# A change to a kernel

A Trainium2 kernel in raw Bass. Each change is traced through the code before it is run; then its result is given, and at the end why.

## The inputs

From the reference program:

~~~python
D_MODEL = 1024
BATCH = 1
SEQ = 256
DEPTH = 1
A_HEADS = 8
A_HEAD_DIM = 64
A_WIDTH = A_HEADS * A_HEAD_DIM
MOBA_BLOCK = 256
MOBA_TOPK = 3
MOBA_Q_CHUNK = 32
B_HEADS = 8
B_NOPE = 64
B_ROPE = 32
B_V = 64
B_WIDTH = B_HEADS * B_V
Q_LORA = 256
KV_LORA = 128
MLA_Q_BLOCK = 128
PEER_HEADS = 8
PEER_NKEYS = 128
PEER_EXPERTS = PEER_NKEYS * PEER_NKEYS
PEER_HALF = 128
PEER_QDIM = 2 * PEER_HALF
PEER_TOPK = 16
PEER_TOKEN_CHUNK = 128
ROPE_THETA = 10000.0
RMS_EPS = 1e-6
IN_WIDTHS = (A_WIDTH, A_WIDTH, A_WIDTH, Q_LORA, KV_LORA, B_ROPE, D_MODEL, D_MODEL)
IN_TOTAL = 3 * A_WIDTH + Q_LORA + KV_LORA + B_ROPE + 2 * D_MODEL
DEPTH_2 = 2
PLE_DIM = 256
N_EVEN = (DEPTH_2 + 1) // 2
N_ODD = DEPTH_2 // 2
A_WIDTH_2 = D_MODEL // 2
A_GROUPS = 4
A_GROUP_DIM = A_WIDTH_2 // A_GROUPS
A_CHUNK = 128
B_HEADS_2 = 4
B_HEAD_DIM = (D_MODEL // 2) // B_HEADS_2
B_WIDTH_2 = B_HEADS_2 * B_HEAD_DIM
B_CONV = 4
B_CHUNK = 64
C_HEADS = 8
C_HEAD_DIM = D_MODEL // (2 * C_HEADS)
Q_BLOCK = 128
def setup_inputs(seed=0):
    out = dict(first_inputs(seed))
    for name, value in second_inputs(seed + 1).items():
        if name != "x":
            out[name + "_2"] = value
    return out
def setup_inputs(seed=0):
    import zlib
    import numpy as np
    out = dict(_drawn_inputs(seed))
    spreads = {}
    factors = {'mix_norm_g': 7.725,
     'q_norm_g': 8.0,
     'kv_norm_g': 8.0,
     'ffn_norm_g': 26.08,
     'gmlp_v_gain_2': 3.643,
     'gdn_a_log_2': 3.092,
     'attn_q_gain_2': 2.991,
     'attn_k_gain_2': 3.301,
     'diff_lambda_2': 5.582,
     'ln_ple_2': 5.002}
    for name, (base, spread) in spreads.items():
        noise = np.random.default_rng([zlib.crc32(name.encode()), seed]).standard_normal(out[name].shape)
        drawn = base * np.exp(spread * noise) if base else spread * noise
        out[name] = __import__('jax').numpy.asarray(drawn.astype(out[name].dtype))
    for name, factor in factors.items():
        out[name] = (out[name] * factor).astype(out[name].dtype)
    return out
~~~

## The kernel

This version passes the check below. Parts that the changes do not touch are left out, as marked.

~~~python
from contextlib import ExitStack
import math
import numpy as np
import concourse.bass as bass
from concourse import mybir
F32 = mybir.dt.float32
F32R = mybir.dt.float32r
BF16 = mybir.dt.bfloat16
U32 = mybir.dt.uint32
I32 = mybir.dt.int32
ACT = mybir.ActivationFunctionType
ALU = mybir.AluOpType
AX_X = mybir.AxisListType.X
P = 128
SEQ, D = 256, 1024
NT = SEQ // P
KD = D // P
NEG = -1e30
LOWEST = -3.0e38
EPS = 1e-6
A_H, A_DH = 8, 64
B_H, B_NOPE, B_ROPE, B_V = 8, 64, 32, 64
B_DK = B_NOPE + B_ROPE
Q_LORA, KV_LORA = 256, 128
VC_W = 512 + Q_LORA + KV_LORA + B_ROPE
PE_H, NKEYS, TOPK = 8, 128, 16
G_H, G_DK, G_CH = 4, 128, 64
M_G = 4
C_H, C_DH = 8, 64
# ... lines 30 to 33 left out
LAM_INIT = 0.8 - 0.6 * math.exp(-0.3)
RING = 4
# ... lines 36 to 39 left out
R_START, R_QUERY, R_LAST, R_EVEN, R_MLP, R_PLE, R_ODD = 0, 1, 2, 3, (4, 7), (5, 8), 6
# ... lines 41 to 49 left out
R_KG = R_QG + 64
R_SG = R_KG + 64
R_LAM = R_SG + 128
R_ALOG = R_LAM + 256
R_DT = R_ALOG + 4
# ... lines 55 to 60 stand in the diff
        first[name] = len(plan)
        plan.extend((src, "row", k, c0, width) for k in blocks)
    def cols(name, src, blocks):
        first[name] = len(plan)
# ... lines 65 to 78 left out
    rows("v", "expert_v", range(NKEYS), 0, D)
    rows("zba", "w_in_e", range(KD), 2560, 520)
    cols("qkv_e", "w_qkv_e", range(12))
    rows("uv", "w_in_e", range(KD), 0, 1024)
# ... lines 83 to 91 stand in the diff
                plan.append((f"w_mlp1_{layer}", "col", f, 0, D))
            if f:
                plan.append((f"w_mlp2_{layer}", "row", f - 1, 0, D))
        rows(f"ple{layer}", f"w_ple_{layer}", range(PLE // P), 0, D)
        rows(f"gate{layer}", f"w_gate_{layer}", range(KD), 0, D)
# ... lines 97 to 103 stand in the diff
STEPS = SEQ // QUAD
LOOPED = HALF - 4
MLP_SKIP = 3
MLP_ROUNDS = (D_FF // P - 2) // 2
# ... lines 108 to 128 left out
def share(semaphore, signals):
    base, shared = 0, {}
    for name, count in signals:
        shared[name] = (semaphore, base)
        base += count
    return shared
SHARED = {
    **share("acc_read_dve", [("ev_" + g, 2 if g == "kvup" else 4) for g in (
        "qk", "vc", "qup", "kvup", "br_a", "br_b", "wout", "v", "out_e", "mlp0", "ple0",
        "v1", "out_o", "mlp1", "ple1")]),
    **share("raw_qk1", [("raw_q1", 4), ("raw_k1", 4)]),
    **share("acc_read_act", [("ev_ga", 4), ("ev_gb", 4), ("ev_zba", 2), ("ev_uv", 4), ("ev_gate0", 4),
# ... lines 141 to 151 stand in the diff
                          ("kbe", 1), ("o_ss", 2),
                          ("lam_exp", 1), ("qk_root", 2), ("o1_ss", 4)]),
    **share("small_dve", [("angles", 1), ("rope_a", 1), ("cn", 1), ("cT", 3), ("rope_q", 1),
# ... lines 155 to 161 stand in the diff
    **share("small_pe", [("gcT", 2), ("gcrow", 2), ("mix", 2)]),
}
def program(nc, ins, out):
    ctx = ExitStack()
    with ctx:
# ... lines 167 to 170 left out
        def sem(name):
            name = SHARED.get(name, (name, 0))[0]
            if name not in sems:
                sems[name] = ctx.enter_context(nc.semaphore(name))
            return sems[name]
        def upto(name, value):
            return value + SHARED.get(name, (name, 0))[1]
        KB = 1024
        BIG, HT, MISC = 48 * KB, 176 * KB, 192 * KB
        w_raw = at("w_raw", 0, [P, RING, 1024])
        w_hi = at("w_hi", 16 * KB, [P, RING, 1024], F32R)
        w_lo = at("w_lo", 32 * KB, [P, RING, 1024], F32R)
        hT_hi = at("hT_hi", HT, [P, KD, SEQ], F32R)
        hT_lo = at("hT_lo", HT + 8 * KB, [P, KD, SEQ], F32R)
# ... lines 185 to 190 left out
        ident = small("ident", [P, P])
# ... lines 192 to 208 left out
        causal1 = at("causal1", HOT2 + 2 * KB, [P, 3 * P])
# ... lines 210 to 215 left out
        rstd = small("rstd", [P, 2])
# ... lines 217 to 224 left out
        stat = small("stat", [P, 64])
        sq16 = small("sq16", [P, 16])
# ... lines 227 to 230 left out
        mx1 = small("mx1", [P, 16, 2])
        sum1 = small("sum1", [P, 16, 2])
# ... lines 233 to 238 left out
        X = big("X", 120, [P, NT, D])
# ... lines 240 to 242 left out
        VC = big("VC", 8, [P, NT, VC_W])
# ... lines 244 to 249 left out
        QB = big("QB", 48, [P, NT, B_H, B_DK])
# ... lines 251 to 286 left out
        rows = big("rows", 0, [P, R_ALL])
# ... lines 288 to 307 left out
        aT = big("aT", 101, [P, NT, G_H, P])
# ... lines 309 to 330 left out
        Q1 = big("Q1", 9, [P, NT, D])
        K1 = big("K1", 17, [P, NT, D])
        V1 = big("V1", 25, [P, NT, D])
        QKT = big("QKT", 33, [P, 16, SEQ])
        ALIBI = big("ALIBI", 49, [P, C_H, 3 * P])
        S1 = big("S1", 61, [P, 2, 3 * P])
        PR1 = big("PR1", 64, [P, 4, 3 * P])
        PT1 = big("PT1", 70, [P, 2, 3 * P])
        O1 = big("O1", 73, [P, NT, D])
        SQ = big("SQ", 81, [P, NT, D])
# ... lines 341 to 351 left out
        acc = [ctx.enter_context(nc.psum_tensor(f"acc{i}", [P, 512], F32)) for i in range(4)]
        col = [ctx.enter_context(nc.psum_tensor(f"col{i}", [P, 512], F32)) for i in range(2)]
        mb = [ctx.enter_context(nc.psum_tensor(f"mb{i}", [P, 512], F32)) for i in range(2)]
# ... lines 355 to 364 left out
        def have_rstd(eng, which, t=NT - 1):
            eng.wait_ge(sem("rstd"), NT * which + t + 1)
        iota_ps = acc[0][:, 0:P]
        first_ps = acc[0][:, P:P + SEQ]
        index_ps = acc[1]
# ... lines 370 to 375 stand in the diff
        sp_a, sp_e, sp_u, sp_l, sp_low, sp_sum = (mb[1][:, 8 * i:8 * i + 8] for i in range(6))
        block = ctx.enter_context(nc.Block())
        def src_of(j):
            name, kind, b, c0, width = PLAN[j]
# ... lines 380 to 400 left out
        def acc_full(eng, g, bank):
            if bank < 3:
                eng.wait_ge(sem("acc_full"), 3 * GROUPS.index(g) + bank + 1)
            else:
                used(eng, last_of[g])
        def used(eng, j, i=0):
            eng.wait_ge(sem(f"used{j % RING}"), upto(f"used{j % RING}", j // RING + i + 1))
        @block.sync
        def _(sp):
            sp.dma_start(X[:, 0, :], x_dram[:, 0, :]).then_inc(sem("x0_in"), 16)
            sp.dma_start(cols[:, :], ins["cols"]).then_inc(sem("cols_in"), 16)
            def load(j, src=None, i=0):
# ... lines 413 to 421 left out
                sp.dma_start(dst, src_of(j) if src is None else src).then_inc(sem(f"raw{s}"), 16)
            j = 0
            while j < len(PLAN):
# ... lines 425 to 428 left out
                if j == FIRST["query"] + 8:
                    sp.wait_ge(sem("ev_wout"), upto("ev_wout", 4))
                    sp.dma_start(x_spill, X[:, :, :]).then_inc(sem("x_spilled"), 16)
# ... lines 432 to 459 left out
        def _(pe):
            mm = nc.tensor.matmul
            def chunk_in(j, i=0):
                pe.wait_ge(sem(f"hi{j % RING}"), upto(f"hi{j % RING}", j // RING + i + 1))
                pe.wait_ge(sem(f"lo{j % RING}"), upto(f"lo{j % RING}", j // RING + i + 1))
# ... lines 465 to 483 left out
            def row_group(g, freed, hi=None, lo=None, blocks=None, norm=None, before=None,
                          stream=None):
                j0 = FIRST[g]
                hi = hi or (lambda k: lambda t: hT_hi[:, k, t * P:(t + 1) * P])
                lo = lo or (lambda k: lambda t: hT_lo[:, k, t * P:(t + 1) * P])
                count = last_of[g] - j0 + 1
                for k in range(count):
                    b = k if blocks is None else blocks[k]
                    if norm is not None:
                        block_in(norm, k)
                    if stream and b % 2 == 0:
                        pe.wait_ge(sem(stream + "_E"), upto(stream + "_E", b // 2 + 1))
                    if before and k in before[::2]:
                        before[before.index(k) + 1]()
                    row_chunk(j0 + k, 0, hi(b), lo(b), k == 0, k == count - 1, freed)
# ... lines 499 to 528 left out
            def fills(name, banks, n0=0):
                for b, parts in enumerate(banks):
                    if b + n0 >= 2:
                        pe.wait_ge(sem(name + "_E"), upto(name + "_E", b + n0 - 1))
                    for c, src in parts:
                        rows_, n = src.shape[1], src.shape[0]
                        m = pe.transpose(mb[b % 2][0:rows_, c:c + n], src, ident[:, :])
                    m.then_inc(sem(name + "_T"), 1)
            pe.wait_ge(sem("ident"), 2)
# ... lines 538 to 550 left out
                pe.wait_ge(sem("qa_E"), upto("qa_E", 4))
# ... lines 552 to 567 left out
                    pe.wait_ge(sem("masked"), u - 1)
# ... lines 569 to 586 left out
                pe.wait_ge(sem("pT_E"), upto("pT_E", u + 1))
# ... lines 588 to 765 left out
            pe.wait_ge(sem("tok_E"), upto("tok_E", 6))
# ... lines 767 to 789 left out
                    x.then_inc(sem("fT_T"), 1)
            pe.wait_ge(sem("fT_E"), upto("fT_E", 4))
            pe.wait_ge(sem("fT_A"), upto("fT_A", 4))
# ... lines 793 to 834 left out
            pe.wait_ge(sem("oc_E"), upto("oc_E", 2))
# ... lines 836 to 862 left out
            for k in range(KD // 2, KD):
                if k % 2 == 0:
                    pe.wait_ge(sem("oc_E"), upto("oc_E", k // 2 + 1))
# ... lines 866 to 900 left out
                row_group(f"gate{layer}", f"ev_ple{layer}", norm=turn)
            raw_T(T_MLP[0], "ev_out_e")
            mlp(0, "ev_out_e")
            gated_projection(0)
# ... lines 905 to 917 stand in the diff
                h, r = w // 2, slice(C_DH * (w % 2), C_DH * (w % 2) + C_DH)
                q, k = QKT[r, h, :], QKT[r, C_H + h, :]
                mm(col[w % 2][:, 0:P], q[:, 0:P], k[:, 0:P], start=True, stop=True)
# ... lines 921 to 946 stand in the diff
        @block.scalar
        def _(act):
            f = nc.scalar.activation
            counts = {}
            def then(ins, name):
                counts[name] = counts.get(name, 0) + 1
                ins.then_inc(sem(name), 1)
                act.wait_ge(sem(name), upto(name, counts[name]))
            def split(j, i=0):
                s = j % RING
                act.wait_ge(sem(f"raw{s}"), upto(f"raw{s}", (j // RING + 1 + i) * 16))
# ... lines 958 to 960 left out
                f(w_hi[:, s, 0:w], w_raw[:, s, 0:w], ACT.Copy).then_inc(sem(f"hi{s}"), 1)
            done = [0]
            def split_to(j):
                while done[0] < min(j, len(PLAN)):
                    split(done[0])
                    done[0] += 1
            def row_squares(name, rows_):
                for t in rows_:
                    for h in range(2):
                        act.wait_ge(sem(name), upto(name, 2 * t + h + 1))
                        c = slice(h * 512, (h + 1) * 512)
                        f(junk[:, t, c], X[:, t, c], ACT.Square, scale=D ** -0.5,
                          accum_out=ss[:, t, h:h + 1]).then_inc(sem("ss"), 1)
            def turned(turn, dst=hT_hi, first=None):
                for k in range(KD):
                    if k % 2 == 0:
                        act.wait_ge(sem("xnT"), 4 * turn + k // 2 + 1)
                    f(dst[:, k, :], banks_of(turn)[k // 2][:, (k % 2) * SEQ:(k % 2 + 1) * SEQ],
                      ACT.Copy, scale=gain_of(turn, k)).then_inc(sem("hT_hi"), 1)
                    if first and k == 1:
                        first()
            def evacuate(g, dst, func, ev, which):
                have_rstd(act, which)
                for t in range(NT):
                    for n in range(2):
                        acc_full(act, g, 2 * t + n)
                        o = dst(t, n)
                        f(o, acc[2 * t + n][:, 0:o.shape[1]], func,
                          scale=rstd[:, t:t + 1]).then_inc(sem(ev), 1)
            halves = lambda m: lambda t, n: m[:, t, n * 512:(n + 1) * 512]
            def stream_hi(name, fills=range(4)):
                for b in fills:
                    act.wait_ge(sem(name + "_T"), upto(name + "_T", b + 1))
                    f(hT_hi[:, 2 * b:2 * b + 2, :].rearrange("p k s -> p (k s)"), mb[b % 2][:, :],
                      ACT.Copy).then_inc(sem(name + "_H"), 1)
            act.wait_ge(sem("eps"), 1)
            nc.scalar.dma_start(X[:, 1, :], x_dram[:, 1, :]).then_inc(sem("x1_in"), 16)
# ... lines 998 to 1000 left out
            for t in range(NT):
                act.wait_ge(sem("x1_in" if t else "x0_in"), 16)
                for h in range(2):
                    c = slice(h * 512, (h + 1) * 512)
                    f(junk[:, t, c], X[:, t, c], ACT.Square, scale=D ** -0.5,
                      accum_out=ss[:, t, h:h + 1]).then_inc(sem("ss"), 1)
# ... lines 1007 to 1011 left out
            for t in range(NT):
                then(f(junk[:, 0, 0:Q_LORA], VC[:, t, 512:512 + Q_LORA], ACT.Square,
                       accum_out=stat[:, t:t + 1]), "css")
                then(f(junk[:, 0, 0:KV_LORA], VC[:, t, 768:768 + KV_LORA], ACT.Square,
                       accum_out=stat[:, 2 + t:3 + t]), "css")
# ... lines 1017 to 1024 left out
                  ACT.Copy).then_inc(sem("qa_E"), 1)
# ... lines 1026 to 1028 left out
            def copy_probs(u, dst, full, free, n, signal):
                act.wait_ge(sem(full), upto(full, n + 1))
                if n >= 2:
                    act.wait_ge(sem(free), upto(free, n - 1))
                f(dst[:, n % 2, :], mb[n % 2][:, 0:3 * P], ACT.Copy).then_inc(sem(signal), 1)
# ... lines 1034 to 1043 left out
                act.wait_ge(sem("masked"), u + 1)
# ... lines 1045 to 1178 left out
            act.wait_ge(sem("tok_E"), upto("tok_E", 4))
# ... lines 1180 to 1223 left out
                act.wait_ge(sem("fT_T"), upto("fT_T", n + 1))
                f(fT[:, n % 4, n // 4, :, :].rearrange("p h d -> p (h d)"), mb[1][:, :],
                  ACT.Copy).then_inc(sem("fT_A"), 1)
# ... lines 1227 to 1240 left out
            for t in range(NT):
                split_to(FIRST["out_e"] + (6 if t == 0 else KD))
                act.wait_ge(sem("o_E"), 2 * t + 2)
                for h in range(G_H):
                    x = f(decA[:, t, h, :], Ot[:, t, h, :], ACT.Square, scale=G_DK ** -0.5,
                          accum_out=stat[:, 4 * t + h:4 * t + h + 1])
# ... lines 1247 to 1250 left out
            def mlp(layer):
                j0 = FIRST[f"mlp{layer}"]
                f0 = layer * D_FF // P
                def relu2(blk, j, i, s):
# ... lines 1255 to 1257 left out
                    f(H_r[:, s, :], col[s][:, 0:SEQ], ACT.Relu).then_inc(sem("relu"), 1)
                    act.wait_ge(sem("relu"), blk + 1 + f0)
                    f(H_q[:, s, :], H_r[:, s, :], ACT.Square).then_inc(sem("square"), 1)
# ... lines 1261 to 1291 left out
            def head_squares(g):
                for t in range(NT):
                    for n in range(2):
                        act.wait_ge(sem("raw_" + g), upto("raw_" + g, 2 * t + n + 1))
                        f(SQ[:, t, n * 512:(n + 1) * 512], acc[2 * t + n][:, :], ACT.Square,
                          scale=rstd[:, t:t + 1]).then_inc(sem("ev_" + g), 1)
            for m, nxt in enumerate(("k1", "v1")):
                split_to(FIRST[nxt] + 3)
                have_rstd(act, R_ODD)
# ... lines 1301 to 1338 stand in the diff
            mlp(1)
            gated_projection(1)
            split_to(len(PLAN))
        @block.gpsimd
        def _(pool):
            g = nc.gpsimd
            counts = {}
            def then(ins, name):
                counts[name] = counts.get(name, 0) + 1
                ins.then_inc(sem(name), 1)
                pool.wait_ge(sem(name), upto(name, counts[name]))
            g.memset(epsc[:, :], EPS).then_inc(sem("eps"), 1)
# ... lines 1351 to 1362 left out
            def rest(j, i=0):
                s = j % RING
                pool.wait_ge(sem(f"hi{s}"), upto(f"hi{s}", j // RING + 1 + i))
# ... lines 1366 to 1368 left out
                g.tensor_tensor(w_lo[:, s, 0:w], w_raw[:, s, 0:w], w_hi[:, s, 0:w].bitcast(F32),
                                ALU.subtract).then_inc(sem(f"lo{s}"), 1)
# ... lines 1371 to 1413 left out
                        sem("rstd"), 1)
# ... lines 1415 to 1423 left out
                pool.wait_ge(sem("tok_E"), upto("tok_E", 6))
# ... lines 1425 to 1456 left out
            while j < len(PLAN):
                if j in norm_at:
                    row_rstd()
                if j == FIRST["zba"] + 3:
                    have_rstd(pool, R_LAST)
                    g.tensor_scalar(r12, rstd[:, :], 1.0, None, ALU.mult).then_inc(sem("r1_kept"), 1)
                if j == FIRST["zba"] + 5:
# ... lines 1464 to 1466 left out
                    g.tensor_tensor(r12, r12, rstd[:, :], ALU.mult).then_inc(sem("r12"), 1)
                for layer in range(2):
                    if j == FIRST[f"ple{layer}"]:
                        row_rstd()
                        have_rstd(pool, R_MLP[layer])
                        g.tensor_tensor(rsq, rstd[:, :], rstd[:, :], ALU.mult).then_inc(
# ... lines 1473 to 1483 left out
                if j == FIRST["out_e"]:
                    pool.wait_ge(sem("l2_ss"), upto("l2_ss", 1))
                    then(g.tensor_scalar(sq16[:, :], sq16[:, :], EPS, None, ALU.add), "pool")
                    g.tensor_tensor(sq16[:, :], sq16[:, :], minus_half[:, :], ALU.pow).then_inc(
# ... lines 1488 to 1500 stand in the diff
                    r = stat[:, 4 * t:4 * t + 4]
                    pool.wait_ge(sem("o_ss"), upto("o_ss", t + 1))
                    then(g.tensor_scalar(r, r, EPS, None, ALU.add), "pool")
                    g.tensor_tensor(r, r, minus_half[:, 0:4], ALU.pow).then_inc(sem("o_r"), 1)
# ... lines 1505 to 1507 left out
        def _(dve):
            v = nc.vector
            counts = {}
            def then(ins, name="dve"):
                counts[name] = counts.get(name, 0) + 1
                ins.then_inc(sem(name), 1)
                dve.wait_ge(sem(name), upto(name, counts[name]))
            def go(ins, name="dve"):
                counts[name] = counts.get(name, 0) + 1
                ins.then_inc(sem(name), 1)
# ... lines 1518 to 1526 left out
            def turned(turn, hi=hT_hi, lo=hT_lo, first=None):
                for k in range(KD):
                    if k % 2 == 0:
                        dve.wait_ge(sem("hT_hi"), KD * turn + k + 2)
                    v.scalar_tensor_tensor(
# ... lines 1532 to 1534 left out
                        op0=ALU.mult, op1=ALU.subtract).then_inc(sem("hT"), 1)
                    if first and k == 1:
                        first()
            def stream_T(name, fills=range(4)):
                for b in fills:
                    dve.wait_ge(sem(name + "_H"), upto(name + "_H", b + 1))
                    k = slice(2 * b, 2 * b + 2)
                    v.tensor_tensor(hT_lo[:, k, :].rearrange("p k s -> p (k s)"), mb[b % 2][:, :],
                                    hT_hi[:, k, :].bitcast(F32).rearrange("p k s -> p (k s)"),
                                    ALU.subtract).then_inc(sem(name + "_E"), 1)
# ... lines 1545 to 1549 left out
            def evac(g, dst, which=None):
                if which is not None:
                    have_rstd(dve, which)
                for t, n, a in banks(g):
                    o = dst(t, n)
                    if which is None:
                        i = v.tensor_copy(o, a[:, 0:o.shape[1]])
                    else:
                        i = v.tensor_scalar(o, a[:, 0:o.shape[1]], rstd[:, t:t + 1], None, ALU.mult)
                    (then if (t, n) == (1, 1) else go)(i, "ev_" + g)
            def half(m):
                return lambda t, n: m[:, t, n * 512:(n + 1) * 512]
            def residual(g, old=X):
                for t, n, a in banks(g):
                    c = slice(n * 512, (n + 1) * 512)
                    if g.startswith("mlp"):
                        x = v.scalar_tensor_tensor(out=X[:, t, c], in0=a[:, :], scalar=rsq[:, t:t + 1],
                                                   in1=old[:, t, c], op0=ALU.mult, op1=ALU.add)
                    else:
                        x = v.tensor_tensor(X[:, t, c], a[:, :], old[:, t, c], ALU.add)
                    x.then_inc(sem("ev_" + g), 1)
            def copies(name, fill_dst):
                for b, dst in enumerate(fill_dst):
                    dve.wait_ge(sem(name + "_T"), upto(name + "_T", b + 1))
                    then(v.tensor_copy(dst, mb[b % 2][0:dst.shape[0], 0:dst.shape[1]]), name + "_E")
# ... lines 1575 to 1628 left out
            def masked(dst, src, mask, top, scale, name):
                for t, (a, b) in enumerate(((0, P), (P, 3 * P))):
                    i = v.tensor_tensor_reduce(dst[:, a:b], src[:, a:b], mask[:, a:b], 1.0, LOWEST,
                                               ALU.add, ALU.max, top[:, t:t + 1])
                    if t == 0:
                        go(i)
                then(i)
                then(v.tensor_scalar(top, top, -scale, None, ALU.mult), name)
# ... lines 1637 to 1776 left out
            dve.wait_ge(sem("pk_T"), upto("pk_T", 1))
            then(v.tensor_copy(gT[:, :], mb[0][:, 0:SEQ]))
            then(v.tensor_copy(i1T[:, :], mb[0][:, SEQ:2 * SEQ]), "pk_E")
            dve.wait_ge(sem("pk_T"), upto("pk_T", 2))
# ... lines 1781 to 1923 left out
                dve.wait_ge(sem("fT_T"), upto("fT_T", n + 1))
# ... lines 1925 to 2023 left out
            def mlp(layer):
                j0 = FIRST[f"mlp{layer}"]
                f0 = layer * D_FF // P
                def squares(blk, s):
# ... lines 2028 to 2030 left out
                    v.tensor_tensor(H_lo[:, s, :], H_q[:, s, :], H_hi[:, s, :].bitcast(F32),
                                    ALU.subtract).then_inc(sem("H"), 1)
# ... lines 2033 to 2042 left out
            def gated_projection(layer):
                turned(T_PLE[layer])
                evac(f"ple{layer}", half(G2))
                for b in range(5):
# ... lines 2047 to 2050 left out
                    if b:
                        dve.wait_ge(sem("dve"), counts["dve"] - (b < 4))
                        t, c = (b - 1) // 2, slice(((b - 1) % 2) * 512, ((b - 1) % 2 + 1) * 512)
                        v.tensor_tensor(X[:, t, c], acc[b - 1][:, :], X[:, t, c], ALU.add).then_inc(
                            sem(f"x_ple{layer}"), 1)
            turned(T_MLP[0])
            mlp(0)
            gated_projection(0)
            turned(T_ODD)
            dve.wait_ge(sem("causal"), 6)
# ... lines 2061 to 2068 stand in the diff
                then(v.tensor_tensor_reduce(SQ[:, 0, 0:64], lam[0], lam[1], 1.0, 0.0, ALU.mult,
                                            ALU.add, stat[:, n:n + 1]), "lam_dots")
            assert R_KG == R_QG + C_DH
            dve.wait_ge(sem("hT"), KD * (T_ODD + 1))
            then(v.tensor_copy(head_gain, rows[:, R_QG:R_QG + 2 * C_DH]))
            have_rstd(dve, R_ODD)
            for m, (g, src) in enumerate((("q1", Q1), ("k1", K1))):
# ... lines 2076 to 2078 left out
                x = src[:, :, :].rearrange("p t (n d) -> p (t n) d", d=C_DH)
                y = SQ[:, :, :].rearrange("p t (n d) -> p (t n) d", d=C_DH)
                dve.wait_ge(sem("ev_" + g), upto("ev_" + g, 4))
                then(v.tensor_reduce(sq32[:, :], y, AX_X, ALU.add), "qk_ss")
# ... lines 2083 to 2145 stand in the diff
def kernel(**inputs):
    import concourse.bacc as bacc
    from concourse.bass_utils import run_bass_kernel_spmd
    a = {k: np.ascontiguousarray(x) for k, x in inputs.items()}
# ... lines 2150 to 2199 left out
    ins = {k: nc.dram_tensor(f"in_{k}", x.shape, mybir.dt.from_np(x.dtype),
# ... lines 2201 to 2205 left out
~~~

## The check

Each version is built for the chip and then run in the instruction-level simulator with its race detector on. The run must end, and the outputs must be finite and agree with the reference within bounds. A version can fail by a data race, a semaphore race, a deadlock, NaN or inf, wrong values, a read of memory that it has not written, or a refusal by the build. The simulator fills memory that was never written with NaN and refuses most reads of bytes that still belong to an earlier tile. The race detector takes semaphore waits and drains, with what follows from them, as order. Queue order serves between TensorE's matmuls and transposes, except in the row-tile case below; on another engine it does not order a compute instruction's write after an earlier compute instruction's read, whatever the distance. It also counts as data races, when nothing orders them, two engines on one PSUM bank and 32-partition quadrant, reads included; two matmuls from different row tiles of one tiling mode into one bank and quadrant; and two Pool instructions in which different Q7 cores both read or both write the same 16 partitions, the cores being counted from each operand's start partition. A wait on an engine's compute instruction covers its earlier compute instructions. Most reads of SBUF or PSUM bytes last written under another tensor's name are refused, padding included.

## Change 1, to the kernel above

~~~diff
--- before.py
+++ after.py
@@ -55,6 +55,7 @@
 R_ALL = R_DT + 4
 N_FREQ = A_DH // 2 + B_ROPE // 2
 ROWS_OVER = -(-R_ALL // SEQ)
+OUT_ORDER = [(0, 0), (0, 1), (1, 0), (1, 1), (0, 2), (1, 2), (0, 3), (1, 3)]
 def chunk_plan():
     plan, first = [], {}
     def rows(name, src, blocks, c0, width):
@@ -83,9 +84,13 @@
     rows("out_e", "w_out_e", range(KD), 0, D)
     for layer in range(2):
         if layer:
-            for n, name in enumerate(("q1", "k1", "v1")):
+            for n, name in enumerate(("q1", "k1")):
                 rows(name, "w_qkv_o", range(KD), n * D, D)
-            rows("out_o", "w_out_o", range(KD), 0, D)
+            first["v1"] = len(plan)
+            plan.extend(("w_qkv_o", "pair", b, 2 * D + 512 * n, D) for n in range(2)
+                        for b in range(KD // 2))
+            first["out_o"] = len(plan)
+            plan.extend(("w_out_o", "pair", b, 512 * n, D) for n, b in OUT_ORDER)
         first[f"mlp{layer}"] = len(plan)
         for f in range(D_FF // P + 1):
             if f < D_FF // P:
@@ -97,7 +102,7 @@
     return plan, first
 PLAN, FIRST = chunk_plan()
 GROUPS = ["qk", "vc", "ga", "qup", "kvup", "br_a", "br_b", "wout", "v", "zba", "uv", "out_e",
-          "mlp0", "ple0", "gate0", "q1", "k1", "v1", "out_o", "mlp1", "ple1", "gate1"]
+          "mlp0", "ple0", "gate0", "q1", "k1", "mlp1", "ple1", "gate1"]
 U0, V0 = FIRST["u"], FIRST["v"]
 HALF = NKEYS // 2
 QUAD = 4
@@ -141,11 +146,11 @@
                              ("ev_q1", 4), ("ev_k1", 4), ("ev_gate1", 4)]),
     **share("x_gated", [("x_ple0", 4), ("x_ple1", 4)]),
     **share("filled", [("qa_T", 4), ("c_T", 2), ("pT", 16), ("y_T", 2), ("m_T", 4),
-                       ("pk_T", 2), ("tok_T", 6), ("fT_T", 8), ("oc_T", 4), ("qk1_T", 8), ("aT", 8),
-                       ("o1_T", 4)]),
+                       ("pk_T", 2), ("tok_T", 6), ("fT_T", 8), ("oc_T", 4), ("qm_T", 4), ("km_T", 4),
+                       ("aT", 8)]),
     **share("fill_read_dve", [("qb_E", 8), ("yA_E", 2), ("y_E", 2), ("m_E", 4), ("pk_E", 2),
-                              ("tok_E", 6), ("fT_E", 4), ("oc_E", 4), ("qk1_E", 8), ("o1_E", 4)]),
-    **share("fill_read_act", [("qa_E", 4), ("pT_E", 16), ("fT_A", 4), ("aT_E", 8)]),
+                              ("tok_E", 6), ("fT_E", 4), ("oc_E", 4), ("km_E", 4), ("o1_E", 4)]),
+    **share("fill_read_act", [("qa_E", 4), ("pT_E", 16), ("fT_A", 4), ("qm_E", 4)]),
     **share("stream_hi", [("yA_H", 2), ("y_H", 2), ("m_H", 4), ("oc_H", 4), ("o1_H", 4)]),
     **share("small_act", [("trig", 1), ("crms", 2), ("best_exp", 1), ("alog", 1), ("sp_exp", 1), ("beta", 1),
                           ("sp_ln", 1), ("l2_ss", 1), ("egc", 1), ("v_ss", 1), ("qd", 1),
@@ -155,7 +160,7 @@
                           ("rope_k", 1), ("rope_b", 2), ("y", 4), ("best", 1), ("picks", 1),
                           ("x_final", 4), ("sp", 2), ("g_ready", 1), ("k_map", 1),
                           ("q_map", 1), ("kb_map", 1), ("kd_factor", 1), ("y0", 1), ("oc", 2), ("lam_dots", 2),
-                          ("o1", 2)]),
+                          ("o1", 4)]),
     **share("small_pool", [("l2_r", 1), ("v_mean", 1), ("vb", 1), ("v_r", 1), ("gv", 1), ("kd", 1),
                            ("dec_q", 1), ("zg", 1), ("o_r", 2),
                            ("o1_r", 4)]),
@@ -370,6 +375,7 @@
         is_ps = acc[1]
         gelu_ps = [acc[2], acc[3]]
         ba = stat[:, 0:16].rearrange("p (t n) -> p t n", t=NT)
+        inv1 = stat[:, 8:40].rearrange("p (w t) -> p w t", t=NT)
         head_r = col[0][:, 0:32]
         head_gain = col[1][:, 0:2 * C_DH]
         sp_x, sp_d, sp_r = stat[:, 40:48], sq32[:, 0:8], sq32[:, 16:24]
@@ -905,13 +911,33 @@
             raw_T(T_ODD, "x_ple0")
             row_group("q1", "x_ple0", norm=T_ODD)
             row_group("k1", "ev_q1")
-            row_group("v1", "ev_k1")
-            pe.wait_ge(sem("qk1"), 2)
-            fills("qk1", [[(kk * SEQ + t * P, (Q1 if b < 4 else K1)[:, t, (2 * (b % 4) + kk) * P:
-                                                                 (2 * (b % 4) + kk + 1) * P])
-                           for kk in range(2) for t in range(NT)] for b in range(8)])
-            pe.wait_ge(sem("qk1_E"), upto("qk1_E", 8))
-            pe.wait_ge(sem("ev_v1"), upto("ev_v1", 4))
+            def values_w(n, k):
+                j, kk = FIRST["v1"] + 4 * n + k // 2, k % 2
+                s = j % RING
+                if kk == 0:
+                    chunk_in(j)
+                w = slice(kk * 512, kk * 512 + 512)
+                for t in range(NT):
+                    o, rows_ = acc[2 * n + t], slice(t * P, (t + 1) * P)
+                    if k == 0:
+                        pe.wait_ge(sem("ev_k1"), upto("ev_k1", 2 * n + t + 1))
+                    mm(o[:, :], hT_hi[:, k, rows_], w_hi[:, s, w], start=k == 0, stop=False)
+                    mm(o[:, :], hT_hi[:, k, rows_], w_lo[:, s, w], start=False, stop=False)
+                    m = mm(o[:, :], hT_lo[:, k, rows_], w_hi[:, s, w], start=False, stop=k == KD - 1)
+                    if k == KD - 1 and t == 0:
+                        m.then_inc(sem("v1_full"), 1)
+                if kk:
+                    m.then_inc(sem(f"used{s}"), 1)
+            def head_maps(src):
+                return [[(kk * SEQ + t * P, src[:, t, (2 * b + kk) * P:(2 * b + kk + 1) * P])
+                         for kk in range(2) for t in range(NT)] for b in range(4)]
+            for k in range(KD):
+                if k == 4:
+                    pe.wait_ge(sem("qk1"), 1)
+                    fills("qm", head_maps(Q1))
+                values_w(0, k)
+            values_w(1, 0)
+            values_w(1, 1)
             def scores1(w):
                 if w >= 2:
                     pe.wait_ge(sem("masked1"), w - 1)
@@ -921,26 +947,85 @@
                 mm(col[w % 2][:, P:3 * P], q[:, P:2 * P], k, start=True, stop=True).then_inc(
                     sem("scores1"), 1)
             def head_values1(h):
-                pe.wait_ge(sem("aT_E"), upto("aT_E", h + 1))
+                pe.wait_ge(sem("aT_E"), h + 1)
+                if h % 4 == 0:
+                    pe.wait_ge(sem("ev_v1"), upto("ev_v1", 2 + h // 2))
+                if h >= 4 and h % 2 == 0:
+                    pe.wait_ge(sem("o1"), upto("o1", h // 2 - 1))
+                c = 256 * (h % 2)
                 values(h, PT1[:, h % 2, :], lambda kt: V1[:, kt, h * P:(h + 1) * P],
-                       lambda t: acc[2 * t + h // 4][:, (h % 4) * P:(h % 4 + 1) * P], "pv1")
-            for w in range(4):
-                scores1(w)
+                       lambda t: acc[h // 2 % 2][:, c + t * P:c + (t + 1) * P], "pv1")
+            def o1_map(b, bank):
+                pe.wait_ge(sem("o1"), upto("o1", b + 1))
+                for kk in range(2):
+                    for t in range(NT):
+                        m = pe.transpose(bank[:, kk * SEQ + t * P:kk * SEQ + (t + 1) * P],
+                                         O1[:, t, (2 * b + kk) * P:(2 * b + kk + 1) * P], ident[:, :])
+                m.then_inc(sem("o1_T"), 1)
+            out_bank = [[acc[2], acc[3]], [col[0], col[1]]]
+            def out_part(n, k, t):
+                s = (FIRST["out_o"] + OUT_ORDER.index((n, k // 2))) % RING
+                o, rows_ = out_bank[n][t], slice(t * P, (t + 1) * P)
+                w = slice(k % 2 * 512, k % 2 * 512 + 512)
+                mm(o[:, :], hT_hi[:, k, rows_], w_hi[:, s, w], start=k == 0, stop=False)
+                mm(o[:, :], hT_hi[:, k, rows_], w_lo[:, s, w], start=False, stop=False)
+                m = mm(o[:, :], hT_lo[:, k, rows_], w_hi[:, s, w], start=False, stop=k == KD - 1)
+                if k % 2 and t:
+                    m.then_inc(sem(f"used{s}"), 1)
+                elif k == KD - 1:
+                    m.then_inc(sem("out_full"), 1)
+            def out_w(n, k):
+                if k % 2 == 0:
+                    chunk_in(FIRST["out_o"] + OUT_ORDER.index((n, k // 2)))
+                    pe.wait_ge(sem("o1_E"), upto("o1_E", k // 2 + 1))
+                for t in range(NT):
+                    out_part(n, k, t)
+            pe.wait_ge(sem("qk1"), 2)
+            pe.wait_ge(sem("qm_E"), upto("qm_E", 4))
+            key_maps = head_maps(K1)
+            fills("km", key_maps[0:1])
+            fills("km", key_maps[1:2], n0=1)
+            pe.wait_ge(sem("km_E"), upto("km_E", 1))
+            scores1(0)
+            scores1(1)
+            fills("km", key_maps[2:4], n0=2)
+            scores1(2)
+            scores1(3)
+            pe.wait_ge(sem("km_E"), upto("km_E", 4))
             for h in range(C_H):
                 if h + 2 < C_H:
                     scores1(2 * h + 4)
                     scores1(2 * h + 5)
                 pe.wait_ge(sem("attn1"), h + 1)
+                if h in (5, 7):
+                    pe.wait_ge(sem("o1_E"), upto("o1_E", (h - 3) // 2))
                 causal_fills(h, PR1[:, (2 * h) % 4, :], "aT", "aT_E")
                 if h:
                     head_values1(h - 1)
+                if h in (4, 6):
+                    o1_map((h - 4) // 2, mb[1])
+                if h < 3:
+                    values_w(1, 2 * h + 2)
+                    values_w(1, 2 * h + 3)
+                if h in (5, 7):
+                    if h == 5:
+                        pe.wait_ge(sem("ev_v1"), upto("ev_v1", 4))
+                    out_w(0, h - 5)
+                    out_w(0, h - 4)
             head_values1(C_H - 1)
-            for part in range(2):
-                pe.wait_ge(sem("o1"), upto("o1", part + 1))
-                fills("o1", [[(kk * SEQ + t * P, O1[:, t, (4 * part + 2 * b + kk) * P:
-                                                    (4 * part + 2 * b + kk + 1) * P])
-                              for kk in range(2) for t in range(NT)] for b in range(2)], n0=2 * part)
-            row_group("out_o", None, stream="o1")
+            o1_map(2, mb[0])
+            pe.wait_ge(sem("masked1"), 2 * C_H)
+            for k in range(4):
+                out_w(1, k)
+            o1_map(3, mb[1])
+            for n in range(2):
+                for k in (4, 5):
+                    out_w(n, k)
+            for n in range(2):
+                out_w(n, 6)
+            for t in range(NT):
+                for n in range(2):
+                    out_part(n, KD - 1, t)
             raw_T(T_MLP[1], "ev_out_o")
             mlp(1, "ev_out_o")
             gated_projection(1)
@@ -1301,38 +1386,51 @@
                 if m == 1:
                     act.wait_ge(sem("qk_ss"), 1)
                 head_squares(("q1", "k1")[m])
-                split_to(FIRST[nxt] + 7)
+                split_to(FIRST[nxt] + (7 if m == 0 else 5))
                 if m == 0:
                     act.wait_ge(sem("lam_dots"), upto("lam_dots", 2))
                     f(stat[:, 2:4], stat[:, 0:2], ACT.Exp).then_inc(sem("lam_exp"), 1)
                 act.wait_ge(sem("qk_ss"), m + 1)
                 f(sq32[:, :], sq32[:, :], ACT.Sqrt, bias=epsc[:, 0:1], scale=1.0 / C_DH).then_inc(
                     sem("qk_root"), 1)
-            split_to(FIRST["out_o"] + 4)
-            def squares1(part):
-                act.wait_ge(sem("pv1"), 4 * part + 4)
-                for t in range(NT):
-                    for h in range(4):
-                        i = 8 * part + 4 * t + h
-                        x = f(SQ[:, t, (4 * part + h) * P:(4 * part + h + 1) * P],
-                              acc[2 * t + part][:, h * P:(h + 1) * P], ACT.Square, scale=P ** -0.5,
-                              accum_out=sq16[:, i:i + 1])
-                    x.then_inc(sem("o1_ss"), 1)
-            for w in range(2 * C_H):
-                act.wait_ge(sem("masked1"), w + 1)
-                if w >= 4:
-                    act.wait_ge(sem("aT"), upto("aT", (w - 4) // 2 + 1))
-                f(PR1[:, w % 4, 0:P], S1[:, w % 2, 0:P], ACT.Exp, bias=mx1[:, w, 0:1],
-                  accum_out=sum1[:, w, 0:1]).then_inc(sem("exp1a"), 1)
-                f(PR1[:, w % 4, P:3 * P], S1[:, w % 2, P:3 * P], ACT.Exp, bias=mx1[:, w, 1:2],
-                  accum_out=sum1[:, w, 1:2]).then_inc(sem("exp1"), 1)
-                if w % 2 and w > 1:
-                    copy_probs(0, PT1, "aT", "pv1", w // 2 - 1, "aT_E")
-                if w == 2 * (C_H // 2 + 1) + 1:
-                    squares1(0)
-            copy_probs(0, PT1, "aT", "pv1", C_H - 1, "aT_E")
-            squares1(1)
-            stream_hi("o1")
+            for b in range(4):
+                act.wait_ge(sem("qm_T"), upto("qm_T", b + 1))
+                f(QKT[:, 2 * b:2 * b + 2, :].rearrange("p a s -> p (a s)"), mb[b % 2][:, :],
+                  ACT.Copy).then_inc(sem("qm_E"), 1)
+            split_to(FIRST["v1"] + 8)
+            def squares1(p):
+                act.wait_ge(sem("pv1"), 2 * p + 2)
+                for hh in range(2):
+                    for t in range(NT):
+                        c = 256 * hh + t * P
+                        x = f(SQ[:, t, (2 * p + hh) * P:(2 * p + hh + 1) * P], acc[p % 2][:, c:c + P],
+                              ACT.Square, scale=inv1[:, 4 * p + 2 * hh, t:t + 1],
+                              accum_out=sq16[:, 4 * p + 2 * hh + t:4 * p + 2 * hh + t + 1])
+                x.then_inc(sem("o1_ss"), 1)
+            def o1_hi(b, bank):
+                act.wait_ge(sem("o1_T"), b + 1)
+                f(hT_hi[:, 2 * b:2 * b + 2, :].rearrange("p k s -> p (k s)"), bank[:, :],
+                  ACT.Copy).then_inc(sem("o1_H"), 1)
+            for h in range(C_H):
+                for w in (2 * h, 2 * h + 1):
+                    act.wait_ge(sem("masked1"), w + 1)
+                    if w >= 4:
+                        act.wait_ge(sem("aT"), upto("aT", (w - 4) // 2 + 1))
+                    f(PR1[:, w % 4, 0:P], S1[:, w % 2, 0:P], ACT.Exp, bias=mx1[:, w, 0:1], scale=-1.0,
+                      accum_out=sum1[:, w, 0:1]).then_inc(sem("exp1a"), 1)
+                    f(PR1[:, w % 4, P:3 * P], S1[:, w % 2, P:3 * P], ACT.Exp, bias=mx1[:, w, 1:2],
+                      scale=-1.0, accum_out=sum1[:, w, 1:2]).then_inc(sem("exp1"), 1)
+                if h < 4:
+                    split_to(FIRST["out_o"] + h + 1)
+                if h in (3, 5, 7):
+                    squares1((h - 3) // 2)
+                if h in (5, 7):
+                    o1_hi((h - 5) // 2, mb[1])
+            split_to(FIRST["out_o"] + 6)
+            squares1(3)
+            o1_hi(2, mb[0])
+            split_to(FIRST["out_o"] + 7)
+            o1_hi(3, mb[1])
             split_to(FIRST["mlp1"] + 3)
             row_squares("ev_out_o", (0,))
             turned(T_MLP[1])
@@ -1488,13 +1586,14 @@
                         sem("l2_r"), 1)
                 if j == FIRST["out_e"]:
                     delta_and_gmlp_maps()
-                if j == FIRST["out_o"] + 4:
-                    for n in range(2 * NT):
+                for n in range(4):
+                    if j == FIRST["out_o"] + (4, 4, 5, 6)[n]:
                         r = sq16[:, 4 * n:4 * n + 4]
                         pool.wait_ge(sem("o1_ss"), upto("o1_ss", n + 1))
-                        then(g.tensor_scalar(r, r, EPS, None, ALU.add), "pool")
+                        then(g.tensor_scalar(r, r, 1.0 / P, EPS, ALU.mult, ALU.add), "pool")
                         then(g.tensor_tensor(r, r, minus_half[:, 0:4], ALU.pow), "pool")
-                        g.tensor_scalar(r, r, 1.0 - LAM_INIT, None, ALU.mult).then_inc(
+                        r = r.rearrange("p (h t) -> p h t", h=2)
+                        g.tensor_tensor(r, r, inv1[:, 4 * n:4 * n + 4:2, :], ALU.mult).then_inc(
                             sem("o1_r"), 1)
                 if j in (FIRST["out_e"] + 6, FIRST["mlp0"]):
                     t = int(j == FIRST["mlp0"])
@@ -2061,8 +2160,8 @@
             dve.wait_ge(sem("iota"), 4)
             for h in range(C_H):
                 then(v.scalar_tensor_tensor(out=ALIBI[:, h, :], in0=dist[:, :],
-                                            scalar=-2.0 ** (-8.0 * (h + 1) / C_H), in1=causal1[:, :],
-                                            op0=ALU.mult, op1=ALU.add))
+                                            scalar=2.0 ** (-8.0 * (h + 1) / C_H), in1=causal1[:, :],
+                                            op0=ALU.mult, op1=ALU.subtract))
             for n in range(2):
                 lam = [rows[:, R_LAM + 64 * (2 * n + i):R_LAM + 64 * (2 * n + i + 1)]
                        for i in range(2)]
@@ -2083,63 +2182,99 @@
                 dve.wait_ge(sem("qk_root"), upto("qk_root", m + 1))
                 then(v.reciprocal(head_r, sq32[:, :]))
                 if m == 0:
-                    then(v.tensor_scalar(head_r, head_r, C_DH ** -0.5, None, ALU.mult))
+                    then(v.tensor_scalar(head_r, head_r, -C_DH ** -0.5, None, ALU.mult))
                 dve.wait_ge(sem("raw_" + g), upto("raw_" + g, 4))
                 then(v.tensor_tensor(x, x, over(head_r, [P, 32, C_DH], 2), ALU.mult))
                 then(v.tensor_tensor(x, x, over(head_gain[:, m * C_DH:(m + 1) * C_DH],
                                                 [P, 32, C_DH], 1), ALU.mult), "qk1")
             dve.wait_ge(sem("lam_exp"), upto("lam_exp", 1))
-            then(v.tensor_scalar(stat[:, 4:5], stat[:, 2:3], stat[:, 3:4], LAM_INIT, ALU.subtract,
-                                 ALU.add))
-            evac("v1", half(V1), R_ODD)
-            copies("qk1", [QKT[:, 2 * b:2 * b + 2, :].rearrange("p a s -> p (a s)")
-                           for b in range(8)])
+            then(v.tensor_scalar(stat[:, 4:5], stat[:, 3:4], stat[:, 2:3], LAM_INIT, ALU.subtract,
+                                 ALU.subtract))
+            sub_gain = rows[:, R_SG:R_SG + P]
+            then(v.tensor_scalar(sub_gain, sub_gain, 1.0 - LAM_INIT, None, ALU.mult))
+            copies("km", [QKT[:, 8 + 2 * b:10 + 2 * b, :].rearrange("p a s -> p (a s)")
+                          for b in range(4)])
+            def values_out(n):
+                for t in range(NT):
+                    if t == 0:
+                        dve.wait_ge(sem("v1_full"), n + 1)
+                    else:
+                        used(dve, FIRST["v1"] + 4 * n + 3)
+                    v.tensor_scalar(V1[:, t, n * 512:(n + 1) * 512], acc[2 * n + t][:, :],
+                                    rstd[:, t:t + 1], None, ALU.mult).then_inc(sem("ev_v1"), 1)
             def masked1(w):
                 dve.wait_ge(sem("scores1"), w + 1)
                 if w >= 2:
                     dve.wait_ge(sem("exp1"), w - 1)
-                masked(S1[:, w % 2, :], col[w % 2], ALIBI[:, w // 2, :], mx1[:, w, :], 1.0,
-                       "masked1")
-            def heads_out1(part):
-                for t in range(NT):
-                    dve.wait_ge(sem("o1_r"), upto("o1_r", NT * part + t + 1))
-                    for h in range(4):
-                        i, c = 8 * part + 4 * t + h, (4 * part + h) * P
+                for t, (a, b) in enumerate(((0, P), (P, 3 * P))):
+                    i = v.tensor_tensor_reduce(S1[:, w % 2, a:b], col[w % 2][:, a:b],
+                                               ALIBI[:, w // 2, a:b], 1.0, -LOWEST, ALU.add,
+                                               ALU.min, mx1[:, w, t:t + 1])
+                    if t == 0:
+                        go(i)
+                i.then_inc(sem("masked1"), 1)
+            def probs1(h):
+                dve.wait_ge(sem("aT"), upto("aT", h + 1))
+                if h >= 2:
+                    dve.wait_ge(sem("pv1"), h - 1)
+                v.tensor_copy(PT1[:, h % 2, :], mb[h % 2][:, 0:3 * P]).then_inc(sem("aT_E"), 1)
+            def heads_out1(p):
+                dve.wait_ge(sem("o1_r"), upto("o1_r", p + 1))
+                for hh in range(2):
+                    h = 2 * p + hh
+                    for t in range(NT):
                         x = v.scalar_tensor_tensor(
-                            out=O1[:, t, c:c + P], in0=acc[2 * t + part][:, h * P:(h + 1) * P],
-                            scalar=sq16[:, i:i + 1], in1=rows[:, R_SG:R_SG + P], op0=ALU.mult,
+                            out=O1[:, t, h * P:(h + 1) * P],
+                            in0=acc[p % 2][:, 256 * hh + t * P:256 * hh + (t + 1) * P],
+                            scalar=sq16[:, 2 * h + t:2 * h + t + 1], in1=sub_gain, op0=ALU.mult,
                             op1=ALU.mult)
-                then(x, "o1")
+                x.then_inc(sem("o1"), 1)
+            def o1_lo(b, bank):
+                dve.wait_ge(sem("o1_H"), upto("o1_H", b + 1))
+                k = slice(2 * b, 2 * b + 2)
+                v.tensor_tensor(hT_lo[:, k, :].rearrange("p k s -> p (k s)"), bank[:, :],
+                                hT_hi[:, k, :].bitcast(F32).rearrange("p k s -> p (k s)"),
+                                ALU.subtract).then_inc(sem("o1_E"), 1)
             masked1(0)
             masked1(1)
+            values_out(0)
             for h in range(C_H):
                 if h + 1 < C_H:
                     masked1(2 * h + 2)
                     masked1(2 * h + 3)
+                if h:
+                    probs1(h - 1)
+                if h in (5, 7):
+                    o1_lo((h - 5) // 2, mb[1])
                 dve.wait_ge(sem("exp1"), 2 * h + 2)
-                s01 = sum1[:, 2 * h:2 * h + 2, :]
-                then(v.reciprocal(s01, s01))
-                then(v.tensor_scalar(sum1[:, 2 * h + 1, :], sum1[:, 2 * h + 1, :], stat[:, 4:5],
-                                     None, ALU.mult))
+                then(v.reciprocal(inv1[:, 2 * h:2 * h + 2, :], sum1[:, 2 * h:2 * h + 2, :]))
+                then(v.scalar_tensor_tensor(out=sum1[:, 2 * h + 1, :], in0=inv1[:, 2 * h + 1, :],
+                                            scalar=stat[:, 4:5], in1=sum1[:, 2 * h, :], op0=ALU.mult,
+                                            op1=ALU.mult))
                 p0, p1 = PR1[:, (2 * h) % 4, :], PR1[:, (2 * h + 1) % 4, :]
-                halves = ((0, P), (P, 3 * P))
-                for t, (a, b) in enumerate(halves):
-                    i = v.tensor_scalar(p1[:, a:b], p1[:, a:b], sum1[:, 2 * h + 1, t:t + 1], None,
-                                        ALU.mult)
+                for t, (a, b) in enumerate(((0, P), (P, 3 * P))):
+                    i = v.scalar_tensor_tensor(out=p0[:, a:b], in0=p1[:, a:b],
+                                               scalar=sum1[:, 2 * h + 1, t:t + 1], in1=p0[:, a:b],
+                                               op0=ALU.mult, op1=ALU.add)
+                i.then_inc(sem("attn1"), 1)
+                if h == 3:
+                    values_out(1)
+                if h in (3, 5):
+                    heads_out1((h - 3) // 2)
+            probs1(C_H - 1)
+            heads_out1(2)
+            o1_lo(2, mb[0])
+            heads_out1(3)
+            o1_lo(3, mb[1])
+            for t in range(NT):
+                for n in range(2):
                     if t == 0:
-                        go(i)
-                then(i)
-                for t, (a, b) in enumerate(halves):
-                    i = v.scalar_tensor_tensor(out=p0[:, a:b], in0=p0[:, a:b],
-                                               scalar=sum1[:, 2 * h, t:t + 1], in1=p1[:, a:b],
-                                               op0=ALU.mult, op1=ALU.subtract)
-                    if t == 0:
-                        go(i)
-                then(i, "attn1")
-            heads_out1(0)
-            heads_out1(1)
-            stream_T("o1")
-            residual("out_o")
+                        dve.wait_ge(sem("out_full"), n + 1)
+                    else:
+                        used(dve, FIRST["out_o"] + OUT_ORDER.index((n, 3)))
+                    c = slice(n * 512, (n + 1) * 512)
+                    v.tensor_tensor(X[:, t, c], (acc[2 + t], col[t])[n][:, :], X[:, t, c],
+                                    ALU.add).then_inc(sem("ev_out_o"), 1)
             turned(T_MLP[1])
             mlp(1)
             gated_projection(1)
~~~

### Trace

1. Hunks in order.
- `OUT_ORDER` is new. In `chunk_plan`, `v1` and `out_o` become "pair" chunks: 8 each, two k-blocks by 512 columns.
- `GROUPS` drops `v1` and `out_o`.
- `SHARED`: `qm_T`, `km_T` replace `qk1_T`; `o1_T` and `aT_E` leave their groups; `km_E` and `qm_E` arrive; `o1` grows to 4.
- `inv1` is a view of `stat[:, 8:40]`.
- PE: `values_w`, `head_maps`, `out_part`, `out_w`, `o1_map`. Banks `acc`, `col` and `mb` are re-dealt.
- ACT: the query maps go through `qm_E`; `squares1` runs per head pair; Exp uses scale -1.
- Pool: `o1_r` runs per pair.
- DVE: ALIBI sign, `km` copies, `values_out`, `probs1`, `heads_out1`, `o1_lo`, final residual.

2. Plan and groups. The query and key groups keep `row_group`. The `acc_full` index of `mlp1` drops by two groups, which agrees with `v1` and `out_o` no longer going through `acc_full`. How `last_of` is computed, and how `src_of` and `load` treat "pair", are in left-out lines; nothing is concluded from them.

3. `values_w(0, k)` on PE. Does it overwrite `acc` banks still being read? At k = 0, t = 0 the bank is acc[0] and the wait is `ev_k1` 1; at t = 1 it is acc[1] with 2. For n = 1 the banks are acc[2] and acc[3], with waits 3 and 4. `head_squares` walks acc[2t+n] in the same order 1..4, and each of its reads first waits on `raw_k1`, DVE's copy of the same bank. Both readers are therefore covered. `used` rises once per chunk, at kk = 1, t = 1. At k = 7, t = 0 the stop matmul raises `v1_full`, and t = 1 carries `used`; no instruction takes two increments.

4. Ring against ACT. `split_to(FIRST["v1"] + 5)` splits chunks v1..v1+4. Chunk v1+4 reuses the slot of v1, freed at `values_w(0, 1)`, before PE's first wait on `qk1`. Chunks v1+5..v1+7 are split after ACT's four query-map copies, and PE's `fills("qm", ...)` needs only `qm_E` 1 and 2 from those copies. No cycle shows here.

5. Query maps. `fills("qm", head_maps(Q1))` has n0 = 0 and four banks: b = 0 to mb[0], b = 1 to mb[1], b = 2 to mb[0] after `qm_E` 1, b = 3 to mb[1] after `qm_E` 2. ACT reads `mb[b % 2]` after `qm_T` b+1. Writer and reader agree on parity. `Q1` is final at `qk1` 1, since that signal sits on its last multiply. PE then waits for `qm_E` 4 before the key maps, so mb[0] and mb[1] are both free at that point, with mb[1] still holding query map 3.

6. Key maps. The helper reads:
`for b, parts in enumerate(banks): if b + n0 >= 2: pe.wait_ge(sem(name + "_E"), upto(name + "_E", b + n0 - 1))`
and the destination is `mb[b % 2][0:rows_, c:c + n]`. The bank comes from b alone; n0 enters only the wait.
- `fills("km", key_maps[0:1])`: b = 0, n0 = 0. No wait, writes mb[0], `km_T` reaches 1.
- `fills("km", key_maps[1:2], n0=1)`: the slice has one element, so b = 0 again. b + n0 = 1, so no wait. It writes mb[0], and `km_T` reaches 2.
- `fills("km", key_maps[2:4], n0=2)`: b = 0 to mb[0] after `km_E` 1; b = 1 to mb[1] after `km_E` 2.
The old odd/even scheme held in the removed `o1` call because its n0 was 0 or 2, both even. Here n0 = 1 breaks the parity.

7. The reader. `copies("km", ...)` on DVE runs: b = 0 waits `km_T` 1 and reads mb[0]; b = 1 waits `km_T` 2 and reads mb[1]. Is the read of mb[0] for map 0 ordered against the second fill's writes to mb[0]? PE's order is: four transposes into mb[0], increment, four more transposes into mb[0], increment, and only then `pe.wait_ge(sem("km_E"), upto("km_E", 1))`. DVE's read waits for 1 only, not 2. Nothing orders the second group of transposes after the read, nor the read after them. TensorE write and VectorE read share all four quadrants of one bank, which is also the collision the Trainium skill's PSUM page describes as wrong data rather than a stall. Could another wait close it? No wait lies between the two `fills` calls, and DVE has none between `km_T` 1 and its copy. The race holds on every schedule.

8. Consequence in values. DVE's b = 1 copy reads mb[1], which still holds query map 3, into `QKT[:, 10:12, :]`. Key heads of map 1 would be wrong as well. That needs the run to get past the race and surfaces at the output, later than step 7.

9. Remaining places, briefly.
- `scores1(0)` writes col[0], where `head_r` lived. `km_E` 1 comes after the `qk1` multiplies in DVE's order, and `then` waited for those; closed.
- `o1_map(0, mb[1])` at h = 4 comes after `head_values1(3)`, which waits `aT_E` 4, the read of mb[1] for h = 3; closed.
- `causal_fills(5, ...)` on mb[1] is preceded by `o1_E` 1; closed.
- `out_w(1, 0)` writes col[0] after `masked1` 16; closed.
- `heads_out1` reads one PSUM operand plus SBUF `sub_gain` and a pointer scalar; legal.
- `ALU.min` with seed `-LOWEST` on negated scores, and Exp with scale -1, agree with the old sign. `stat[:, 4:5]` becomes the negative lambda, and the combination uses add; consistent.
- `inv1` starts at column 8, clear of `stat[:, 0:5]`.

10. Weighing. The certain fault is the second key map fill into mb[0] while DVE may read it. The wrong key map in `QKT[:, 10:12, :]` follows from the same slip but is met later. No earlier deadlock or build refusal shows in the printed lines. The forecast is a data race on PSUM bank mb[0] between PE's transposes and DVE's `km` copy.

Verdict before the run: it fails with a data race (chance of passing: 3 in 100).

### Result

The version failed with a data race.

~~~text
PsumBankConflict: PSUM bank conflict (core 0): DVE READ(mb0) and the earlier PE WRITE(mb0) both use PSUM bank 6, partitions 0-31, and nothing orders them: the earlier instruction is PE instruction #8654 and engine DVE is only synchronized with PE instructions through #8650.
Prior Instruction I-7064 :  PE Matmult out=[dt.float32@mb0_set+384:[[512, 128], [1, 128]]] in=[dt.float32@ident_54_set:[[128, 128], [1, 128]], dt.float32@K1_185_set+1408:[[2048, 128], [1, 128]]] start_tensor_calc=True stop_tensor_calc=True is_transpose=True tile_size=(128, 128) tile_position=(0, 0)  update:S[filled]++1
Current Instruction I-13098 : DVE TensorCopy wait:S[filled]>=53 out=[dt.float32@QKT_187_set+2048:[[4096, 128], [1, 512]]] in=[dt.float32@mb0_set:[[512, 128], [1, 512]]]  update:S[fill_read_dve]++1
~~~

## Trying a fix

Step 6 found the fault: `n0=1` leaves the second fill in mb[0]. PE #8654 is that fill's last transpose, from K1 offset 1408; DVE's copy at filled>=53 is map 0 into QKT offset 2048, ordered only through #8650. One two-map call gives mb[0], mb[1].

~~~diff
--- before.py
+++ after.py
@@ -984,6 +984,5 @@
             pe.wait_ge(sem("qm_E"), upto("qm_E", 4))
             key_maps = head_maps(K1)
-            fills("km", key_maps[0:1])
-            fills("km", key_maps[1:2], n0=1)
+            fills("km", key_maps[0:2])
             pe.wait_ge(sem("km_E"), upto("km_E", 1))
             scores1(0)
~~~

Map 1 now goes to mb[1], which `qm_E` 4 has freed and which the second copy reads. Signals still total four; the last call has even n0 and waits for `km_E` 1 and 2 before reusing the banks. `scores1(0)` still follows `km_E` 1, so no cycle appears. The main risk is a second fault in the later bank, ring or head-pair schedule that this race hid; the printed waits there look closed. Chance of passing: 83 in 100.

The patched version passed the check.

The run confirms that one two-map call removes the conflict and that the check found no second fault behind it; the patched version was not run on a chip. The patch cures the fault: key map 1 gets mb[1], with no wait added and no part of the change given up. `fills` still takes its bank from `b` alone. Mending it there with `b + n0` would reach callers in left-out lines, and no run tested that.

## Why change 1 failed

The rule that decides the case is in the helper: `fills` counts `b` inside the list passed, and `n0` enters only the wait. A piece of a split call keeps the alternation only if it starts at an even position. Before the change, one `qk1` call passed all eight maps, so `b` was the true position and each reuse of a bank waited for its reader.

A chip would be harmed too: whatever the timing, the second copy reads a stale map. If the accesses overlap, the Trainium skill's PSUM page gives `PSUM_COLLISION` and wrong data.

The trace in hindsight. The forecast of the trace was right, and steps 6 and 7 decided it; both hold.

Step 3 calls `raw_k1` "DVE's copy of the same bank", which rests on left-out lines, since its producer is not printed. Step 2 left the handling of "pair" chunks open; the patched version keeps it unchanged and passes, so in the simulator it holds.

The stale query map of step 8 did not show in the failing run, which stopped first. The patched version does not have it, because the same edit sends key map 1 to the bank that the second copy reads.

To carry over. When one call to a bank-alternating helper is split into several, recompute the bank of each piece from the helper's own index: an offset that enters only the wait keeps the parity only if each piece starts at an even position.
